# A change to a kernel

A Trainium2 kernel in Tile for eight cores. Each change is traced through the code before it is run; then its result is given, and at the end why.

## The inputs

From the reference program:

~~~python
D_MODEL = 1024
BATCH = 1
SEQ = 256
DEPTH = 2
GRID_W = 64
CTX_LEN = 256
QBLK = 128
EPS = 1e-6
NEG_INF = -1e30
ROPE_DIM = 64
ROPE_BASE = 10000.0
N_MOD = 9
FFN_DIM = 2816
FFN_RES = 0.5
N_BRANCH = 3
DIFF_D = 64
DIFF_HEADS = D_MODEL // (2 * DIFF_D)
DIFF_V = 2 * DIFF_D
WIN_HEAD_DIM = 64
WIN_Q_HEADS = D_MODEL // WIN_HEAD_DIM
WIN_KV_HEADS = WIN_Q_HEADS // 4
WIN_GROUP = WIN_Q_HEADS // WIN_KV_HEADS
WINDOW = 128
WIN_SCALE = WIN_HEAD_DIM ** -0.5
MLA_HEADS = D_MODEL // 128
MLA_Q_RANK = 384
MLA_KV_RANK = 256
MLA_NOPE = 128
MLA_ROPE = ROPE_DIM
MLA_V = 128
MLA_SCALE = (MLA_NOPE + MLA_ROPE) ** -0.5
MIX_SPLITS = (
    DIFF_HEADS * 2 * DIFF_D,
    DIFF_HEADS * 2 * DIFF_D,
    DIFF_HEADS * DIFF_V,
    WIN_Q_HEADS * WIN_HEAD_DIM,
    WIN_KV_HEADS * WIN_HEAD_DIM,
    WIN_KV_HEADS * WIN_HEAD_DIM,
    MLA_Q_RANK,
    MLA_KV_RANK,
    MLA_ROPE,
    N_BRANCH * D_MODEL,
)
MIX_IN = sum(MIX_SPLITS)
_drawn_inputs = setup_float32
def setup_float32(seed: int = 0) -> dict:
    key = jax.random.key(0)
    ks = jax.random.split(key, 19)
    nrm = lambda k, shape, scale: scale * jax.random.normal(k, shape, jnp.float32)
    return {
        'x': nrm(ks[0], (BATCH, SEQ, D_MODEL), 1.0),
        'c': nrm(ks[1], (BATCH, D_MODEL), 1.0),
        'ctx': nrm(ks[2], (BATCH, CTX_LEN, D_MODEL), 1.0),
        'c_ctx': nrm(ks[3], (D_MODEL,), 1.0),
        'ada_w': nrm(ks[4], (DEPTH, D_MODEL, N_MOD * D_MODEL), 0.3 * D_MODEL ** -0.5),
        'ada_b': nrm(ks[5], (DEPTH, N_MOD * D_MODEL), 0.02),
        'norm_g': 1.0 + nrm(ks[6], (DEPTH, 6, D_MODEL), 0.02),
        'ffn_w_in': nrm(ks[7], (DEPTH, 2, D_MODEL, 2 * FFN_DIM), D_MODEL ** -0.5),
        'ffn_w_out': nrm(ks[8], (DEPTH, 2, FFN_DIM, D_MODEL), FFN_DIM ** -0.5),
        'mix_w_in': nrm(ks[9], (DEPTH, D_MODEL, MIX_IN), D_MODEL ** -0.5),
        'diff_lambda': nrm(ks[10], (DEPTH, 4, DIFF_D), 0.1),
        'diff_subln_g': 1.0 + nrm(ks[11], (DEPTH, DIFF_V), 0.02),
        'win_sink': nrm(ks[12], (DEPTH, WIN_Q_HEADS), 0.5),
        'mla_q_norm_g': 1.0 + nrm(ks[13], (DEPTH, MLA_Q_RANK), 0.02),
        'mla_kv_norm_g': 1.0 + nrm(ks[14], (DEPTH, MLA_KV_RANK), 0.02),
        'mla_w_uq': nrm(ks[15], (DEPTH, MLA_Q_RANK, MLA_HEADS * (MLA_NOPE + MLA_ROPE)), MLA_Q_RANK ** -0.5),
        'mla_w_ukv': nrm(ks[16], (DEPTH, MLA_KV_RANK, MLA_HEADS * (MLA_NOPE + MLA_V)), MLA_KV_RANK ** -0.5),
        'branch_w': nrm(ks[17], (DEPTH, N_BRANCH, D_MODEL, D_MODEL), D_MODEL ** -0.5),
        'mix_w_out': nrm(ks[18], (DEPTH, D_MODEL, D_MODEL), D_MODEL ** -0.5),
    }
def setup_float32(seed=0):
    import zlib
    import numpy as np
    out = dict(_drawn_inputs(seed))
    spreads = {}
    factors = {'norm_g': 5.389,
     'diff_lambda': 5.383,
     'diff_subln_g': 8.0,
     'win_sink': 8.0,
     'mla_q_norm_g': 8.0,
     'mla_kv_norm_g': 8.0}
    for name, (base, spread) in spreads.items():
        noise = np.random.default_rng([zlib.crc32(name.encode()), seed]).standard_normal(out[name].shape)
        drawn = base * np.exp(spread * noise) if base else spread * noise
        out[name] = jnp.asarray(drawn.astype(out[name].dtype))
    for name, factor in factors.items():
        out[name] = (out[name] * factor).astype(out[name].dtype)
    return out
def setup_inputs():
    return {k: jnp.asarray(v).astype(jnp.bfloat16) for k, v in setup_float32(0).items()}
~~~

## The kernel

This version passes the check below. Parts that the changes do not touch are left out, as marked.

~~~python
import math
import numpy as np
import concourse.bass as bass
from concourse import mybir
BF = mybir.dt.bfloat16
F16 = mybir.dt.float16
F32 = mybir.dt.float32
AF = mybir.ActivationFunctionType
ALU = mybir.AluOpType
AX = mybir.AxisListType
ALL = ("core_a", "core_b", "hbm")
NCORE = 8
G8 = [list(range(8))]
D = 1024
KB = 8
EPS = 1e-6
FF = 352
MT = [(0, 128), (128, 128), (256, 96)]
def input_shard_spec():
    return {
        "x": (None, ALL, None),
        "ctx": (None, ALL, None),
        "mla_w_uq": (None, None, ALL),
        "mla_w_ukv": (None, None, ALL),
        "branch_w": (None, None, None, ALL),
    }
# ... lines 27 to 46 left out
SWAP = [i ^ 16 for i in range(32)]
def kernel(tc, ins, outs):
    nc = tc.nc
    from contextlib import ExitStack
    with ExitStack() as st:
        _body(tc, nc, ins, outs[0], st)
def _body(tc, nc, ins, out, st):
    V, S, GP = nc.vector, nc.scalar, nc.gpsimd
    def nosync(after, before):
        tc.add_manual_dep(
            after.ins, before.ins.name,
            mybir.DependencyInfo(mybir.DependencyClass.NoSync, mybir.DependencyReason.DATA), reason="order")
# ... lines 59 to 61 left out
        def _chain(cls, i):
            if cls.last is not None:
                nosync(i, cls.last)
            cls.last = i
            return i
        @classmethod
        def matmul(cls, *a, **k):
            return cls._chain(nc.tensor.matmul(*a, **k))
        @classmethod
        def transpose(cls, *a, **k):
            return cls._chain(nc.tensor.transpose(*a, **k))
    PE.last = None
    class After:
        def __init__(self, eng, ins):
            self.eng, self.first = eng, ins
        def __getattr__(self, name):
            def f(*a, **k):
                i = getattr(self.eng, name)(*a, **k)
                nosync(i, self.first)
                return i
            return f
# ... lines 83 to 88 left out
    tmp = st.enter_context(tc.sbuf_pool(name="tmp", bufs=2))
    pbig = st.enter_context(tc.psum_pool(name="pbig", bufs=4))
    ppj = st.enter_context(tc.psum_pool(name="ppj", bufs=2))
    ptp = st.enter_context(tc.psum_pool(name="ptp", bufs=1))
    pu = st.enter_context(tc.psum_pool(name="pu", bufs=1))
    sy = nc.sync
    sm0 = cst.tile([16, 128], BF, name="sm0")
    sy.dma_start(out=sm0[0:8, :], in_=ins["c"].rearrange("o (k p) -> (o k) p", p=128))
    idf = cst.tile([128, 128], F32, name="idf")
    S.dma_start(out=idf[:], in_=nc.inline_tensor(ident_np, name="c_ident")[:, :])
    S.dma_start(out=sm0[8:16, :], in_=ins["c_ctx"].rearrange("(k p) -> k p", p=128))
    xin = tmp.tile([64, D], BF, name="xin", tag="rpa2", bufs=1)
    S.dma_start(out=xin[0:32, :], in_=ins["x"][0, :, :])
    S.dma_start(out=xin[32:64, :], in_=ins["ctx"][0, :, :])
    S.preload_act_table_set("natural_log_exp_and_others")
    sm1 = cst.tile([96, 128], BF, name="sm1")
    sm2 = cst.tile([18, 128], BF, name="sm2")
    sm3 = cst.tile([12, 128], BF, name="sm3")
# ... lines 107 to 110 left out
    def wdma(o, i):
        ins_ = sy.dma_start(out=o, in_=i)
        if gate[0] is not None:
            tc.add_manual_dep(
                ins_.ins, gate[0].ins.name,
                mybir.DependencyInfo(mybir.DependencyClass.Sync, mybir.DependencyReason.DATA), reason="weight gate")
            gate[0] = None
        if len(whist) >= depth[0]:
            tc.add_manual_dep(
                ins_.ins, whist[-depth[0]].ins.name,
                mybir.DependencyInfo(mybir.DependencyClass.Sync, mybir.DependencyReason.DATA), reason="weight pacing")
        whist.append(ins_)
    def wdma_k(t, src, parts=2):
        n = 8 // parts
        for h in range(parts):
            wdma(t[:, n * h : n * h + n, :], src[:, n * h : n * h + n, :])
    def load_ada(l, b0, n, t):
        src = ins["ada_w"][l].rearrange("(k p) n -> p k n", p=128)
        wdma_k(t, src[:, :, bass.ds(pid * (n * 128) + b0 * 128, n * 128)], parts=2 if n < 6 else 4 if n < 9 else 8)
    ada0 = wp.tile([128, KB * 1216], BF, name="ada0", tag="wmix")
# ... lines 131 to 133 left out
    def load_bias(l, b0, n, r0):
        sy.dma_start(
            out=sm2[r0 : r0 + n, :],
            in_=ins["ada_b"][l, bass.ds(pid * (n * 128) + b0 * 128, n * 128)].rearrange("(i p) -> i p", p=128),
        )
# ... lines 139 to 141 left out
    S.dma_start(out=sm1[:], in_=ins["norm_g"].rearrange("l s (k p) -> (l s k) p", p=128))
    def load_ffn(l, f):
        n = 4 if (l, f) == (0, 0) else 2
        win = wp.tile([128, KB, 2, FF], BF, name=f"win{l}{f}", tag="win")
        src = ins["ffn_w_in"][l, f].rearrange("(k p) (h j) -> p k h j", p=128, h=2)
        for h in range(2):
            wdma_k(win[:, :, h, :], src[:, :, h, bass.ds(pid * FF, FF)], n)
        if (l, f) == (1, 1):
            return win, None
        wout = wp.tile([128, 3, D], BF, name=f"wout{l}{f}", tag="wout")
        for k, (m0, M) in enumerate(MT):
            wdma(wout[0:M, k, :], ins["ffn_w_out"][l, f, bass.ds(pid * FF + m0, M), :])
        return win, wout
    wlast = {}
    def load_last_pair(t, r):
        src = ins["ffn_w_out"][1, 1, r * FF : r * FF + 256, :]
        wdma(t, src.rearrange("(k p) n -> p k n", p=128))
        wlast[r, 0], wlast[r, 1] = t[:, 0, :], t[:, 1, :]
    def load_last_rest(t, r):
        wdma(t[0:96, :], ins["ffn_w_out"][1, 1, r * FF + 256 : r * FF + 352, :])
        wlast[r, 2] = t[0:96, :]
    def load_last_a():
        t = wp.tile([128, KB * 1216], BF, name="wlast_m", tag="wmix")[:, 0 : 9 * D].rearrange("p (k n) -> p k n", k=9)
        for r in range(4):
            load_last_pair(t[:, 2 * r : 2 * r + 2, :], r)
        load_last_rest(t[:, 8, :], 0)
    def load_last_b():
        depth[0] = 3
        for i in range(2):
            t = wp.tile([128, 3, D], BF, name=f"wlast_o{i}", tag="wout")
            load_last_pair(t[:, 0:2, :], 4 + i)
            load_last_rest(t[:, 2, :], 1 + i)
        t = wp.tile([128, KB, 2, FF], BF, name="wlast_i", tag="win")
        t = t[:].rearrange("p k h j -> p (k h j)")[:, 0 : 5 * D].rearrange("p (k n) -> p k n", k=5)
        load_last_pair(t[:, 0:2, :], 6)
        y = ap_.tile([128, 2, D], BF, name="wlast_y", tag="Y1", bufs=1)
# ... lines 178 to 180 left out
        y = ap_.tile([128, 2, D], BF, name="wlast_p", tag="P1", bufs=1)
# ... lines 182 to 189 left out
    cosT = cst.tile([128, 256], F32, name="cosT")
    wdma(o=cosT[:], i=nc.inline_tensor(cos_np, name="c_cos")[:, :])
    sinT = cst.tile([128, 256], F32, name="sinT")
    wdma(o=sinT[:], i=nc.inline_tensor(sin_np, name="c_sin")[:, :])
    maskT = cst.tile([128, 2, 128], F32, name="maskT")
    wdma(o=maskT[:], i=nc.inline_tensor(mask_np, name="c_mask")[:, :, :])
    oneh = cst.tile([128, 8], F32, name="oneh")
# ... lines 197 to 200 left out
    dl = cst.tile([128, 512], BF, name="dl")
    wdma(o=dl[:], i=ins["diff_lambda"].rearrange("l a d -> (l a d)").partition_broadcast(128))
    sink = cst.tile([128, 2, 2], BF, name="sink")
    for l in range(2):
        wdma(o=sink[:, l, :], i=ins["win_sink"][l, bass.ds(pid * 2, 2)].partition_broadcast(128))
    NW = 1216
    def load_mix(l):
        w = wp.tile([128, KB, NW], BF, name=f"wmix{l}", tag="wmix")
        src = ins["mix_w_in"][l].rearrange("(k p) n -> p k n", p=128)
        def ld(dst, width, base, off):
            wdma_k(w[:, :, dst : dst + width], src[:, :, bass.ds(off + base, width)])
# ... lines 212 to 219 left out
        uq = wp.tile([128, 3, 192], BF, name=f"uq{l}", tag="uq")
        wdma(uq[:], ins["mla_w_uq"][l].rearrange("(k p) n -> p k n", p=128))
        ukv = wp.tile([128, 2, 256], BF, name=f"ukv{l}", tag="ukv")
# ... lines 223 to 226 left out
    def load_mix2(l):
        bw = wp.tile([128, 3, KB, 128], BF, name=f"bw{l}", tag="bw", bufs=1)
        for b in range(3):
            wdma_k(bw[:, b, :, :], ins["branch_w"][l, b].rearrange("(k p) n -> p k n", p=128))
        wo = wp.tile([128, KB, D], BF, name=f"wo{l}", tag="wo", bufs=1)
        wdma_k(wo[:], ins["mix_w_out"][l].rearrange("(k p) n -> p k n", p=128), 4)
        return bw, wo
# ... lines 234 to 236 left out
    def batch_b():
        depth[0] = 2
        mixw2[0] = load_mix2(0)
        ffn_w[0, 1] = load_ffn(0, 1)
        adaw[1] = wp.tile([128, KB * 1216], BF, name="ada1", tag="wmix")[:, 0 : KB * 1152].rearrange(
            "p (k n) -> p k n", k=KB)
        load_ada(1, 0, 9, adaw[1])
        ffn_w[1, 0] = load_ffn(1, 0)
        depth[0] = 1
        mixw[1] = load_mix(1)
        depth[0] = 2
        load_last_a()
    def batch_c():
        mixw2[1] = load_mix2(1)
        ffn_w[1, 1] = load_ffn(1, 1)
    identh = cst.tile([128, 128], F16, name="identh")
    V.tensor_copy(identh[:], idf[:])
    identb = cst.tile([128, 128], BF, name="identb")
    V.tensor_copy(identb[:], idf[:])
    onesb = cst.tile([128, 128], BF, name="onesb")
    V.memset(onesb[:], 1.0)
    onesd = cst.tile([128, 128], BF, name="onesd")
    V.memset(onesd[:], 1.0 / D)
    onesf = cst.tile([128, 128], F32, name="onesf")
    V.memset(onesf[:], 1.0)
    p0 = ptp.tile([128, 16], BF, name="p0", tag="tp")
    PE.transpose(p0[:], sm0[:], identb[0:16, 0:16])
    cT = p0[:].rearrange("p (s k) -> p s k", s=2)
    th = tmp.tile([128, 2, KB], F32, name="th_c", tag="thc")
# ... lines 266 to 269 left out
    sc = tmp.tile([128, 2, KB], F32, name="sc", tag="scc")
    silu = cst.tile([128, 2, 2, KB], F16, name="silu")
# ... lines 272 to 275 left out
    def exchange(dst, src, stream, **kind):
        n0 = len(nc.cur_bb.bb.instructions)
        def new():
            return [
                i for i in nc.cur_bb.bb.instructions[n0:]
                if isinstance(i, mybir.InstRemoteDMABroadcastHostgenTriggerAnt)]
        with tc.collective(replica_groups=G8, shared_outs=[dst], sems=1, stream=stream) as cc:
            ready = new()
            if len(triggers) >= 2:
                for i in ready:
                    tc.add_manual_dep(
# ... lines 287 to 292 left out
    def ag(dst, src, pat="R p f -> S p R f", stream=None):
        exchange(dst, src, stream, repeat=pat)
    def a2a(dst, src, pat="R p S f -> S p R f", stream=None):
        exchange(dst, src, stream, rearrange=pat)
    mods = {}
    def ada_part(l, adat, m0, n, r0, pe_after=None, v_after=None):
        ps = ppj.tile([128, n, 4], F32, name=f"ada_ps{l}{m0}", tag="pj")
# ... lines 300 to 307 left out
        own = cst.tile([128, n, 2], F32, name=f"own{l}{m0}")
        hi = tmp.tile([128, n, 2], F32, name=f"adhi{l}{m0}", tag=f"adhi{m0}")
# ... lines 310 to 314 left out
        g = cst.tile([128, n * KB, 2], F32, name=f"mods{l}{m0}")
# ... lines 316 to 319 left out
    def mk_coef(l, which, parts="AG"):
        shift, scale, gate = 3 * which, 3 * which + 1, 3 * which + 2
        if "A" in parts:
            A = cst.tile([128, KB, 2], F32, name=f"A{l}{which}")
            V.scalar_tensor_tensor(
                A[:], mods[l, scale], 1.0,
                nT[:, l, 2 * which, :].unsqueeze(2).to_broadcast([128, KB, 2]), ALU.add, ALU.mult)
            coef[l, which] = (A, mods[l, shift], None)
        if "G" in parts:
            Gt = cst.tile([128, KB, 2], F32, name=f"G{l}{which}")
            V.scalar_tensor_tensor(
                Gt[:], mods[l, gate], 1.0 if which == 1 else 0.5,
                nT[:, l, 2 * which + 1, :].unsqueeze(2).to_broadcast([128, KB, 2]), ALU.mult, ALU.mult)
            coef[l, which] = coef[l, which][0:2] + (Gt,)
    epsT = cst.tile([128, 1], F32, name="epsT")
    V.memset(epsT[:], EPS)
    def rsqrt(src, shape, name):
        v = tmp.tile(shape, F32, name=name + "v", tag=f"rv{shape[1:]}")
        S.activation(v[:], src, AF.Ln, bias=epsT[:])
        r = tmp.tile(shape, F32, name=name + "r", tag=f"rr{shape[1:]}")
        S.activation(r[:], v[:], AF.Exp, scale=-0.5)
        return r
    def bc_t(a):
        return a.unsqueeze(2).to_broadcast([128, KB, 32])
    def bc_k(a):
        return a.unsqueeze(1).to_broadcast([128, KB, 32])
    def sumsq(src, nm):
        sq = tmp.tile([128, KB, 32], BF, name=nm + "sq", tag="sq")
        S.activation(sq[:], src, AF.Square)
        return sq
    def sumsq_mm(sq, nm):
        ps = ppj.tile([128, 32], F32, name=nm + "ss", tag="pj")
        for k in range(KB):
            PE.matmul(ps[:], lhsT=onesd[:], rhs=sq[:, k, :], start=(k == 0), stop=(k == KB - 1))
        return ps
    xres = {}
    hg_op = []
    def pre_norm(s, l, which, nm):
        xr = xres[s]
        sq = sumsq(xr[:], nm + "p")
        A, Sh, _ = coef[l, which]
        xa = tmp.tile([128, KB, 32], F32, name=nm + "xa", tag="xa")
        hg_op.append(V.tensor_tensor(xa[:], xr[:], bc_t(A[:, :, s]), ALU.mult))
        yield
        ss = sumsq_mm(sq, nm + "p")
        rs = rsqrt(ss[:], [128, 32], nm + "pr")
        V.tensor_tensor(xa[:], xa[:], bc_k(rs[:]), ALU.mult)
        hg_op.append(hgather(s, xa, Sh, nm))
    def hgather(s, xa, Sh, nm):
        g = ap_.tile([128, KB, 256], F16, name=nm + "hg", tag=f"hg{s}", bufs=1)
        hm = tmp.tile([128, KB, 32], F16, name=nm + "hm", tag="hm")
        gs = g[:].rearrange("p k (r t) -> p k r t", r=8)
        n = KB if s == 1 else 4
        for h in range(0, KB, n):
            k = slice(h, h + n)
            i = V.tensor_tensor(
                hm[:, k, :], xa[:, k, :], Sh[:, k, s].unsqueeze(2).to_broadcast([128, n, 32]), ALU.add)
            ag(gs[:, k], hm[:, k, :], "R p k t -> S p k R t", stream=f"g{s}{h}")
        hg[s] = g
        return i
    def post_norm(s, l, which, P, nm):
        if which == 1:
            Y = tmp.tile([128, 8, 32], F16, name=nm + "Y", tag=f"Mg{s}", bufs=1)
            a2a(Y[:], P[:].rearrange("p (s t) -> p s t", s=8), stream=f"y{s}")
            yield
            ps = ppj.tile([128, KB, 32], F32, name=nm + "ys", tag="pj")
# ... lines 386 to 390 left out
        else:
            Y = ap_.tile([128, 8, 256], F16, name=nm + "Y", tag=f"Y{s}", bufs=1)
            a2a(Y[:], P[:].rearrange("p s k t -> p s (k t)"), stream=f"y{s}")
            yield
            ps = ppj.tile([128, KB, 32], F32, name=nm + "ys", tag="pj")
# ... lines 396 to 401 left out
        yg = tmp.tile([128, KB, 32], F32, name=nm + "yg", tag="xa")
# ... lines 403 to 407 left out
        xn = ap_.tile([128, KB, 32], F32, name=nm + "xn", tag=f"xres{s}", bufs=2)
        V.tensor_tensor(xn[:], yg[:], xres[s][:], ALU.add)
        xres[s] = xn
    def post_pre(s, l, which, P, nm, nxt):
        yield from post_norm(s, l, which, P, nm)
        if nxt is not None:
            yield from pre_norm(s, l if nxt else l + 1, nxt, nm + "n")
    def run(g):
        for _ in g:
            pass
    def step(g, n=1):
        for _ in range(n):
            next(g, None)
    def evac_partial(psy, P, j):
        o = P[:, :, 2 * j : 2 * j + 2, :].rearrange("p s k t -> p k s t")
        i = psy[:].rearrange("p k (s t) -> p k s t", s=8)
        if j % 2 == 1:
            S.activation(o, i, AF.Copy)
        else:
            V.tensor_copy(o, i)
    class Ffn:
        def __init__(self, s, l, f, nm):
            self.s, self.nm = s, nm
            self.win, self.wout = ffn_w[l, f]
            self.z = tmp.tile([128, 3, 256], F16, name=nm + "z", tag=f"z{s}", bufs=1)
        def up(self, hg, mi):
            m0, M = MT[mi]
            nm = self.nm
            pa = ppj.tile([128, 256], F32, name=nm + f"a{mi}", tag="pj")
            pb = pbig.tile([128, 256], F32, name=nm + f"b{mi}", tag="big")
            for h, ps in ((0, pa), (1, pb)):
# ... lines 439 to 442 left out
                if h == 0:
                    a = tmp.tile([128, 256], F32, name=nm + f"ca{mi}", tag="ffa")
                    V.tensor_scalar(a[0:M, :], pa[0:M, :], -44.0, None, ALU.max)
                    e = tmp.tile([128, 256], F32, name=nm + f"e{mi}", tag="ffe")
                    S.activation(e[0:M, :], a[0:M, :], AF.Exp, scale=-1.0)
                    S.activation(e[0:M, :], e[0:M, :], AF.Ln, bias=1.0)
                    S.activation(e[0:M, :], e[0:M, :], AF.Exp, scale=-1.0)
                    yield
            V.tensor_tensor(a[0:M, :], a[0:M, :], pb[0:M, :], ALU.mult)
            self.v = V.tensor_tensor(self.z[0:M, mi, :], e[0:M, :], a[0:M, :], ALU.mult)
        def down(self):
            nm = self.nm
            P = self.P = ap_.tile([128, 8, KB, 32], F16, name=nm + "P", tag=f"P{self.s}", bufs=1)
            psy = []
            def mms(j, i, kt):
                mb = 2 * j + i
                K = MT[kt][1]
                PE.matmul(
                    psy[j][:, i, :], lhsT=self.wout[0:K, kt, mb * 128 : mb * 128 + 128], rhs=self.z[0:K, kt, :],
                    start=(kt == 0), stop=(kt == 2))
            def begin(j):
                psy.append(pbig.tile([128, 2, 256], F32, name=nm + f"y{j}", tag="big"))
                mms(j, 0, 0)
                mms(j, 0, 1)
            for j in range(3):
                begin(j)
            yield
            for j in range(4):
                if j == 3:
                    begin(j)
                mms(j, 0, 2)
                for kt in range(3):
                    mms(j, 1, kt)
                evac_partial(psy[j], P, j)
                yield
    def rope(dst, src, cs, sn, P, n, nm):
        c_ = cs.unsqueeze(1).to_broadcast([P, n, 256])
        s_ = sn.unsqueeze(1).to_broadcast([P, n, 256])
        sh = tmp.tile([128, n, 256], F32, name=nm + "sh", tag=f"rsh{n}", bufs=1)
        V.stream_shuffle(sh[0:P].rearrange("p n t -> p (n t)"), src.rearrange("p n t -> p (n t)"), SWAP)
        a = tmp.tile([128, n, 256], F32, name=nm + "ra", tag=f"rpa{n}", bufs=1)
        V.tensor_tensor(a[0:P], src, c_, ALU.mult)
        V.tensor_tensor(sh[0:P], sh[0:P], s_, ALU.mult)
        V.tensor_tensor(dst, a[0:P], sh[0:P], ALU.add)
    SC = 0.125
    MSC = (192.0) ** -0.5
    def mix(l, prev):
        last = l == 1
        w, uq, ukv = mixw[l]
        nm = f"m{l}"
        qs = [0] if last else [0, 1]
        def proj_to(o, s, c0, M=128):
            for k in range(KB):
                i = PE.matmul(o, lhsT=w[:, k, c0 : c0 + M], rhs=hg[s][:, k, :], start=(k == 0), stop=(k == KB - 1))
            return i
        def proj(s, c0, tagn):
            ps = ppj.tile([128, 256], F32, name=nm + tagn, tag="pj")
            proj_to(ps[:], s, c0)
            return ps
        L = {}
        after_dve = []
        def latent(s):
            ps = ppj.tile([128, 256], F32, name=nm + f"lat{s}", tag="pj")
            first = proj_to(ps[:], s, 512)
            if s == 0:
                gate[0] = first
                (batch_c if last else batch_b)()
            LPf = tmp.tile([128, 130], F32, name=nm + f"LP{s}", tag="LP")
            LP = LPf[:].bitcast(F16)
            sq = tmp.tile([128, 256], BF, name=nm + f"lsq{s}", tag="lsq")
            S.activation(sq[:], ps[:], AF.Square)
            yield
            pss = ppj.tile([128, 2], F32, name=nm + f"lss{s}", tag="pj")
            for tb in range(2):
                PE.matmul(pss[:, tb : tb + 1], lhsT=sq[:, tb * 128 : tb * 128 + 128], rhs=onesb[:, 0:1], start=True, stop=True)
            V.tensor_copy(LPf[:, 128:130], pss[:])
            if s == 0:
                rope(LP[:, 0:256].unsqueeze(1), ps[:].unsqueeze(1), cosL[:, l, :], sinL[:], 128, 1, nm + "lr")
            else:
                S.activation(LP[:, 0:256], ps[:], AF.Copy, scale=gown[:, l : l + 1])
            Lg = ap_.tile([128, 8, 130], F32, name=nm + f"L{s}", tag=f"L{s}", bufs=1)
            ag(Lg[:], LPf[:], stream="m")
            L[s] = (Lg[:].bitcast(F16), Lg[:, :, 128:130])
        DKQ = ap_.tile([128, 4, 256], F16, name=nm + "DKQ", tag="DKQ")
        WKQ = ap_.tile([128, 4, 256], F16, name=nm + "WKQ", tag="WKQ")
        KN = ap_.tile([128, 512], F16, name=nm + "KN", tag="KN")
        VD = ap_.tile([128, 4, 192], F16, name=nm + "VD", tag="VD")
        VM = ap_.tile([128, 4, 128], F16, name=nm + "VM", tag="VM")
        QN, QR, TG = {}, {}, {}
        def qk(s, T, cq, ck, tagn):
            ps = pbig.tile([128, 2, 256], F32, name=nm + tagn + str(s), tag="big")
            if s == 0:
                proj_to(ps[:, 0, :], 0, cq)
                proj_to(ps[:, 1, :], 0, ck)
                yield
                nonlocal V
                if after_dve:
                    V = After(nc.vector, after_dve[0])
                rope(T[:, 0:2, :], ps[:], cosT[:], sinT[:], 128, 2, nm + tagn)
                V = nc.vector
            else:
                proj_to(ps[:, 0, :], 1, ck)
                if 1 in qs:
                    proj_to(ps[:, 1, :], 1, cq)
                    S.activation(T[:, 2:4, :], ps[:], AF.Copy)
                else:
                    S.activation(T[:, 2, :], ps[:, 0, :], AF.Copy)
                yield
        def vals(s, tb):
            pv = ppj.tile([128, 256], F32, name=nm + f"v{s}{tb}", tag="pj")
            for k in range(KB):
                PE.matmul(
                    pv[:, 0:192], lhsT=hg[s][:, k, tb * 128 : tb * 128 + 128], rhs=w[:, k, 1024:1216],
                    start=(k == 0), stop=(k == KB - 1))
            S.activation(VD[:, 2 * s + tb, :], pv[:, 0:192], AF.Copy)
        def gate_(s, b):
            if b == 0:
                TG[s] = ap_.tile([128, 3, 256], F32, name=nm + f"TG{s}", tag=f"TG{s}")
            ps = proj(s, 640 + b * 128, f"g{s}{b}")
            a = TG[s][:, b, :]
            V.tensor_scalar(a, ps[:], -44.0, None, ALU.max)
            S.activation(a, a, AF.Exp, scale=-1.0)
            S.activation(a, a, AF.Ln, bias=1.0)
            S.activation(a, a, AF.Exp, scale=-1.0)
        rsq = {}
        pin, pin_act = [], []
        def mla_up(s):
            Lg, stat = L[s]
            sv = tmp.tile([128, 2, 2], F32, name=nm + f"sv{s}", tag="sv")
            i = V.tensor_tensor(sv[:, 0, :], stat[:, 0, :], stat[:, 1, :], ALU.add)
            if s == 0:
                nosync(i, hg_op[-1])
            V.tensor_tensor(sv[:, 1, :], stat[:, 3, :], stat[:, 4, :], ALU.add)
            V.tensor_tensor(sv[:, 0, :], sv[:, 0, :], stat[:, 2, :], ALU.add)
            pin.append(V.tensor_scalar(sv[:, 0, :], sv[:, 0, :], 256.0 / 384.0, None, ALU.mult))
            rs = tmp.tile([128, 4], F32, name=nm + f"lrs{s}", tag="lrs")
            S.activation(sv[:], sv[:], AF.Ln, bias=epsT[:], scale=1.0 / 256.0)
            pin_act.append(S.activation(rs[:], sv[:].rearrange("p a b -> p (a b)"), AF.Exp, scale=-0.5))
            if s in qs:
                rq = tmp.tile([128, 2], F32, name=nm + f"rq{s}", tag="rq")
                V.tensor_scalar(rq[:], rs[:, 0:2], MSC, None, ALU.mult)
                rsq[s] = rq
            dg = tmp.tile([128, 2, 128], F32, name=nm + f"dg{s}", tag="dg", bufs=1)
            i = V.tensor_tensor(
                dg[:], idf[:].unsqueeze(1).to_broadcast([128, 2, 128]),
                rs[:, 2:4].unsqueeze(2).to_broadcast([128, 2, 128]), ALU.mult)
            if s == 0:
                after_dve[:] = [i]
            yield
            psb = ppj.tile([128, 256], F32, name=nm + f"psb{s}", tag="pj")
            PE.matmul(psb[:], lhsT=onesf[:], rhs=dg[:].rearrange("p a b -> p (a b)"), start=True, stop=True)
            rb = tmp.tile([128, 256], F32, name=nm + f"rb{s}", tag="rb")
            V.tensor_copy(rb[:], psb[:])
            yield
            ps = ppj.tile([128, 256], F32, name=nm + f"kn{s}", tag="pj")
            for k in range(2):
                PE.matmul(ps[:], lhsT=ukv[:, k, 0:128], rhs=Lg[:, 3 + k, 0:256], start=(k == 0), stop=(k == 1))
            V.tensor_tensor(KN[:, s * 256 : s * 256 + 256], ps[:], rb[:], ALU.mult)
            if s in qs:
                yield
                ps = ppj.tile([128, 256], F32, name=nm + f"qr{s}", tag="pj")
                for k in range(3):
                    PE.matmul(ps[0:64, :], lhsT=uq[:, k, 128:192], rhs=Lg[:, k, 0:256], start=(k == 0), stop=(k == 2))
                QR[s] = ap_.tile([64, 256], F16, name=nm + f"QR{s}", tag=f"QR{s}")
                if s == 0:
                    rope(QR[s][:].unsqueeze(1), ps[0:64, :].unsqueeze(1), cosT[0:64, :], sinT[0:64, :], 64, 1, nm + "qrr")
                else:
                    S.activation(QR[s][:], ps[0:64, :], AF.Copy)
                yield
                ps = ppj.tile([128, 256], F32, name=nm + f"qn{s}", tag="pj")
                for k in range(3):
                    PE.matmul(ps[:], lhsT=uq[:, k, 0:128], rhs=Lg[:, k, 0:256], start=(k == 0), stop=(k == 2))
                QN[s] = ap_.tile([128, 256], F16, name=nm + f"QN{s}", tag=f"QN{s}")
                S.activation(QN[s][:], ps[:], AF.Copy)
            for tb in range(2):
                yield
                pv = ppj.tile([128, 256], F32, name=nm + f"vm{s}{tb}", tag="pj")
                for k in range(2):
                    PE.matmul(
                        pv[:, 0:128], lhsT=Lg[:, 3 + k, tb * 128 : tb * 128 + 128], rhs=ukv[:, k, 128:256],
                        start=(k == 0), stop=(k == 1))
                S.activation(VM[:, 2 * s + tb, :], pv[:, 0:128], AF.Copy, scale=rs[:, 2 + tb : 3 + tb])
        Yg = {}
        class Pair:
            def __init__(self, s, emits, scale, un, sink=False, light=False):
                self.light = light
                self.s, self.un, self.nk = s, un, 512 if s == 0 else 256
                nk = self.nk
                mx = tmp.tile([128, 2], F32, name=un + "mx", tag="mx", bufs=4)
                pss = []
                for c in range(2):
                    pss.append(pbig.tile([128, 512], F32, name=un + f"S{c}", tag="big"))
                rest = [emits[c](pss[c]) for c in range(2)]
                for c in range(2):
                    ps = pss[c]
                    if rest[c] is not None:
                        rest[c]()
                    i = V.reduce_max(mx[:, c : c + 1], ps[:, 0:nk], AX.X, negate=True)
                    while pin:
                        nosync(i, pin.pop())
                nb_ = tmp.tile([128, 2], F32, name=un + "nb", tag="nb", bufs=4)
                den = tmp.tile([128, 2], F32, name=un + "den", tag="den", bufs=4)
                sc = [scale, scale]
                if sink:
                    V.scalar_tensor_tensor(nb_[:], mx[:], scale, sinkn[:, l, :], ALU.mult, ALU.min)
                elif isinstance(scale, float):
                    V.tensor_scalar(nb_[:], mx[:], scale, None, ALU.mult)
                else:
                    V.tensor_tensor(nb_[:], mx[:], scale[:], ALU.mult)
                    sc = [scale[:, 0:1], scale[:, 1:2]]
                self.Pt = []
                for c in range(2):
                    Pt = tmp.tile([128, 512], F16, name=un + f"P{c}", tag="Pt", bufs=4)
                    i = S.activation(
                        Pt[:, 0:nk], pss[c][:, 0:nk], AF.Exp, bias=nb_[:, c : c + 1], scale=sc[c],
                        accum_out=den[:, c : c + 1])
                    while pin_act:
                        nosync(i, pin_act.pop())
                    self.Pt.append(Pt)
                if sink:
                    es = tmp.tile([128, 2], F32, name=un + "es", tag="es", bufs=2)
                    V.tensor_tensor(es[:], nb_[:], sinkf[:, l, :], ALU.add)
                    S.activation(es[:], es[:], AF.Exp)
                    V.tensor_tensor(den[:], den[:], es[:], ALU.add)
                self.rc = tmp.tile([128, 2], F32, name=un + "rc", tag="rc", bufs=4)
                V.reciprocal(self.rc[:], den[:])
            def turn(self):
                nb = self.nk // 128
                pT = ptp.tile([128, 2, 4, 128], F16, name=self.un + "pT", tag="tp")
                self.PT = []
                for c in range(2):
                    for b in range(nb):
                        PE.transpose(pT[:, c, b, :], self.Pt[c][:, b * 128 : b * 128 + 128], identh[:])
                for c in range(2):
                    T = tmp.tile([128, 4, 128], F16, name=self.un + f"PT{c}", tag="PT", bufs=4)
                    if c == 0 or self.light:
                        V.tensor_copy(T[:, 0:nb, :], pT[:, c, 0:nb, :])
                    else:
                        S.activation(T[:, 0:nb, :], pT[:, c, 0:nb, :], AF.Copy)
                    self.PT.append(T)
            def pv(self, c, U, Vt):
                nb = self.nk // 128
                b0 = 0 if self.s == 0 else 2
                for b in range(nb):
                    PE.matmul(U, lhsT=self.PT[c][:, b, :], rhs=Vt(b0 + b), start=(b == 0), stop=(b == nb - 1))
        def kq(s, T, r0, qb):
            q = T[r0 : r0 + 64, 0 if s == 0 else 3, qb * 128 : qb * 128 + 128]
            k = T[r0 : r0 + 64, 1:3, :] if s == 0 else T[r0 : r0 + 64, 2, :]
            return q, k.rearrange("p a t -> p (a t)") if s == 0 else k
        def gather(s, b, yh, gain=None):
            un = nm + f"y{s}{b}"
            pt = ppj.tile([128, 2, 128], F16, name=un + "yt", tag="pj")
            for qb in range(2):
                PE.transpose(pt[:, qb, :], yh[:, qb, :], identh[:])
            pay = tmp.tile([128, 256], F16, name=un + "pay", tag="pay")
            src = pt[:].rearrange("p a b -> p (a b)")
            if gain is None:
                S.activation(pay[:], src, AF.Copy)
            else:
                S.activation(pay[:], src, AF.Copy, scale=gain)
            Yt = ap_.tile([128, 8, 256], F16, name=nm + f"Yg{s}{b}", tag=["Y", "P", "hg"][b] + str(s), bufs=1)
            ag(Yt[:], pay[:], stream=f"h{s}{b}")
            Yg[s, b] = Yt
        class Diff:
            b = 0
            def __init__(self, s):
                self.s = s
                self.p = {}
                self.nq = 2
            def scores(self, qb):
                def emit(c):
                    def f(ps):
                        q, k = kq(self.s, DKQ, 64 * c, qb)
                        PE.matmul(ps[:, 0 : 512 if self.s == 0 else 256], lhsT=q, rhs=k, start=True, stop=True)
                    return f
                if qb == 0:
                    s = self.s
                    self.yu = tmp.tile([128, 2, 128], F32, name=nm + f"yu{s}", tag="yu")
                    self.ssq = tmp.tile([128, 2], F32, name=nm + f"ssq{s}", tag="ssq")
                self.p[qb] = Pair(self.s, [emit(0), emit(1)], SC, nm + f"d{self.s}{qb}")
                rc = self.p[qb].rc
                V.tensor_tensor(rc[:, 1:2], rc[:, 1:2], nlam[:, l : l + 1], ALU.mult)
            def turn(self, qb):
                self.p[qb].turn()
            def values(self, qb):
                if qb == 0:
                    self.U = pu.tile([128, 2, 2, 128], F32, name=nm + f"dU{self.s}", tag="u")
                U, yu, rc = self.U, self.yu, self.p[qb].rc
                for c in range(2):
                    self.p[qb].pv(c, U[:, qb, c, :], lambda b: VD[:, b, 0:128])
                V.tensor_scalar(yu[:, qb, :], U[:, qb, 0, :], rc[:, 0:1], None, ALU.mult)
                V.scalar_tensor_tensor(yu[:, qb, :], U[:, qb, 1, :], rc[:, 1:2], yu[:, qb, :], ALU.mult, ALU.add)
                jk = tmp.tile([128, 128], BF, name=nm + f"jk{self.s}{qb}", tag="jk")
                S.activation(jk[:], yu[:, qb, :], AF.Square, accum_out=self.ssq[:, qb : qb + 1])
                if qb == 1:
                    s = self.s
                    rs = tmp.tile([128, 2], F32, name=nm + f"drs{s}", tag="drs")
                    S.activation(rs[:], self.ssq[:], AF.Ln, bias=epsT[:], scale=1.0 / 128)
                    S.activation(rs[:], rs[:], AF.Exp, scale=-0.5)
                    self.yh = tmp.tile([128, 2, 128], F16, name=nm + f"yh{s}", tag="yh")
                    V.tensor_tensor(self.yh[:], yu[:], rs[:].unsqueeze(2).to_broadcast([128, 2, 128]), ALU.mult)
            def done(self):
                gather(self.s, 0, self.yh, sg[:, l : l + 1])
        class Win(Diff):
            b = 1
            def scores(self, qb):
                def emit(c):
                    def f(ps):
                        s = self.s
                        q, k = kq(s, WKQ, 64 * c, qb)
                        PE.matmul(ps[:, 0 : 512 if s == 0 else 256], lhsT=q, rhs=k, start=True, stop=(s == 1))
                        if s == 0:
                            o = 128 - qb * 128
                            return lambda: PE.matmul(
                                ps[:, o : o + 128], lhsT=identb[:], rhs=maskb[:, qb, :], start=False, stop=True)
                    return f
                self.p[qb] = Pair(self.s, [emit(0), emit(1)], SC, nm + f"w{self.s}{qb}", sink=True, light=True)
            def values(self, qb):
                s = self.s
                if qb == 0:
                    self.U = pu.tile([128, 2, 2, 64], F32, name=nm + f"wU{s}", tag="u")
                    self.yh = tmp.tile([128, 2, 2, 64], F16, name=nm + f"wyh{s}", tag="yh")
                for c in range(2):
                    self.p[qb].pv(c, self.U[:, qb, c, :], lambda b: VD[:, b, 128:192])
                V.tensor_tensor(
                    self.yh[:, qb], self.U[:, qb], self.p[qb].rc[:].unsqueeze(2).to_broadcast([128, 2, 64]), ALU.mult)
            def done(self):
                gather(self.s, 1, self.yh[:].rearrange("p a h d -> p a (h d)"))
        class Mla(Diff):
            b = 2
            def __init__(self, s):
                super().__init__(s)
                self.nq = 1
            def scores(self, _):
                s = self.s
                def emit(qb):
# ... lines 779 to 781 left out
                            PE.matmul(ps[:, 0:512], lhsT=QN[s][:, q0 : q0 + 128], rhs=KN[:, 0:512], start=True, stop=False)
                            for s2_ in range(2):
                                PE.matmul(
                                    ps[:, s2_ * 256 : s2_ * 256 + 256], lhsT=QR[s][:, q0 : q0 + 128],
                                    rhs=L[s2_][0][0:64, 5, 0:256], start=False, stop=(s2_ == 1))
                        else:
                            PE.matmul(ps[:, 0:256], lhsT=QN[s][:, q0 : q0 + 128], rhs=KN[:, 256:512], start=True, stop=False)
                            PE.matmul(
                                ps[:, 0:256], lhsT=QR[s][:, q0 : q0 + 128], rhs=L[1][0][0:64, 5, 0:256],
                                start=False, stop=True)
                    return f
                self.p[0] = Pair(s, [emit(0), emit(1)], rsq[s], nm + f"c{s}", light=True)
            def values(self, _):
                s = self.s
                U = pu.tile([128, 2, 128], F32, name=nm + f"cU{s}", tag="u")
                self.yh = tmp.tile([128, 2, 128], F16, name=nm + f"cyh{s}", tag="yh")
                for qb in range(2):
                    self.p[0].pv(qb, U[:, qb, :], lambda b: VM[:, b, :])
                rc = self.p[0].rc
                V.tensor_tensor(self.yh[:], U[:], rc[:].unsqueeze(2).to_broadcast([128, 2, 128]), ALU.mult)
            def done(self):
                gather(self.s, 2, self.yh)
        mg = {}
        def branch(s, b):
            bw, _ = mixw2[l]
            if b == 0:
                mg[s] = tmp.tile([128, 256], F32, name=nm + f"mg{s}", tag="mg")
            ps = ppj.tile([128, 256], F32, name=nm + f"br{s}{b}", tag="pj")
            for k in range(KB):
                PE.matmul(ps[:], lhsT=bw[:, b, k, :], rhs=Yg[s, b][:, k, :], start=(k == 0), stop=(k == KB - 1))
            if b == 0:
                V.tensor_tensor(mg[s][:], TG[s][:, b, :], ps[:], ALU.mult)
            else:
                t = tmp.tile([128, 256], F32, name=nm + f"mt{s}{b}", tag="mt")
                V.tensor_tensor(t[:], TG[s][:, b, :], ps[:], ALU.mult)
                o = mg[s]
                if b == 2:
                    o = tmp.tile([128, 256], F16, name=nm + f"mh{s}", tag="mh")
                V.tensor_tensor(o[:], mg[s][:], t[:], ALU.add)
                mg[s] = o if b == 2 else mg[s]
        up = {s: mla_up(s) for s in range(2)}
        lat = {s: latent(s) for s in range(2)}
        qkg = {("k", s): qk(s, DKQ, 0, 128, "dk") for s in range(2)}
        qkg.update({("w", s): qk(s, WKQ, 256, 384, "wk") for s in range(2)})
        unit = {}
        for s in qs:
            unit["D", s], unit["W", s], unit["M", s] = Diff(s), Win(s), Mla(s)
        post = {}
        def do(tok):
            c, a = tok[0], [int(x) for x in tok[1:] if x.isdigit()]
            if c == "P":
                step(prev)
                after_dve[:] = [hg_op[-1]]
            elif c == "l":
                step(lat[a[0]])
            elif c == "k":
                step(qkg["k", a[0]])
            elif c == "w":
                step(qkg["w", a[0]])
            elif c == "v":
                vals(a[0], a[1])
            elif c == "g":
                gate_(a[0], a[1])
            elif c == "u":
                step(up[a[0]])
            elif c == "b":
                branch(a[0], a[1])
            elif c == "x":
                if a[0] not in post:
                    post[a[0]] = post_pre(a[0], l, 1, mg[a[0]], f"l{l}pm{a[0]}", 2)
                step(post[a[0]])
            elif c == "L":
                load_last_b()
            elif c == "a":
                ada_part(1, adaw[1], 0, 9, 9)
            else:
                u = unit[tok[1], a[0]]
                if c == "E":
                    u.done()
                else:
                    {"A": u.scores, "B": u.turn, "C": u.values}[c](*a[1:])
        for tok in (ORDER1 if last else ORDER0).split():
            do(tok)
        if last:
            run(post[0])
            return None
        for q in range(3):
            mk_coef(1, q)
        return post[1]
    START = """
        l0 k0 P l0 v00 P k0 v01 w0 P u0 w0 g00 g01 u0 u0 u0 u0 u0 u0 k1 l1
    """
    ORDER0 = START + """
        AD00 v10 l1 w1 AD01 v11 BD00 u1 AW00 CD00 BD01 u1 u1 AW01 CD01 BW00 g02 u1 u1 AM00 CW00 ED0 BW01 u1 u1
        CW01 AD10 BM00 EW0 AD11 CM00 EM0 b00 BD10 AW10 g10 b01 CD10 BD11 b02 x0 AW11 g11 CD11 BW10 x0 ED1 AM10
        CW10 x0 BW11 CW11 x0 BM10 EW1 g12 CM10 EM1 a b10 b11 b12 x1
    """
    ORDER1 = START + """
        AD00 v10 l1 w1 AD01 v11 BD00 u1 AW00 CD00 BD01 u1 u1 AW01 L CD01 BW00 u1 u1 AM00 CW00 ED0 BW01 g02
        CW01 BM00 EW0 CM00 b00 EM0 b01 b02 x0
    """
    def ffn_stage(l, f, which, nxt, nm, prev=None):
        F = {s: Ffn(s, l, f, nm + str(s)) for s in range(2)}
        for mi in range(3):
            run(F[0].up(hg[0], mi))
            if prev is not None:
                step(prev)
        if prev is not None:
            run(prev)
        d = F[0].down()
        step(d)
        first = (l, f) == (0, 0)
        u = F[1].up(hg[1], 0)
        if first:
            step(u)
        run(d)
        p0 = post_pre(0, l, which, F[0].P, nm + "p0", nxt)
        step(p0)
        run(u)
        run(F[1].up(hg[1], 1))
        if first:
            ada_part(0, ada0b, 2, 7, 2)
            mk_coef(0, 0, "G")
        step(p0)
        u = F[1].up(hg[1], 2)
        step(u)
        if first:
            mk_coef(0, 1)
            mk_coef(0, 2)
        step(p0)
        step(u)
        d = F[1].down()
        step(d)
        run(p0)
        if first:
            late_consts(hg_op[-1])
        run(d)
        p1 = post_pre(1, l, which, F[1].P, nm + "p1", nxt)
        step(p1)
        return p1
    def warm(n):
        ps = pu.tile([128, 512], F32, name=f"warm{n}", tag="u")
        for i in range(n):
            PE.matmul(ps[:, 0:256], lhsT=identh[:], rhs=warmh[:], start=True, stop=True)
    warmh = cst.tile([128, 256], F16, name="warmh")
    GP.memset(warmh[:], 0.0)
    hg = {}
    xhat = {}
    def start_x():
        for h in range(2):
            pt = pbig.tile([128, 4, 64], BF, name=f"xt{h}", tag="big")
            for k in range(4):
                kk = h * 4 + k
                PE.transpose(pt[:, k, :], xin[:, kk * 128 : kk * 128 + 128], identb[0:64, 0:64])
            for s in range(2):
                V.tensor_copy(xres[s][:, 4 * h : 4 * h + 4, :], pt[:, :, 32 * s : 32 * s + 32])
    for s in range(2):
        xres[s] = ap_.tile([128, KB, 32], F32, name=f"xr0{s}", tag=f"xres{s}", bufs=2)
    start_x()
    p2 = pbig.tile([128, 18], BF, name="p2", tag="big")
    PE.transpose(p2[:], sm2[:], identb[0:18, 0:18])
    s2 = cst.tile([128, 18], F32, name="s2")
    V.tensor_copy(s2[:], p2[:])
    ada_part(0, ada0a, 0, 2, 0)
    p1 = pbig.tile([128, 96], BF, name="p1", tag="big")
    PE.transpose(p1[:], sm1[:], identb[0:96, 0:96])
    nT = cst.tile([128, 2, 6, KB], F32, name="nT")
    V.tensor_copy(nT[:].rearrange("p l s k -> p (l s k)"), p1[:])
    iss = {s: sumsq_mm(sumsq(xres[s][:], f"i{s}"), f"i{s}") for s in range(2)}
    def start_hat(s):
        rs = rsqrt(iss[s][:], [128, 32], f"i{s}")
        xhat[s] = tmp.tile([128, KB, 32], F32, name=f"xhat{s}", tag="xa")
        return V.tensor_tensor(xhat[s][:], xres[s][:], bc_k(rs[:]), ALU.mult)
    start_hat(0)
    mk_coef(0, 0, "A")
    started = None
    for s in range(2):
        if s == 1:
            nosync(start_hat(1), started)
        A, Sh, _ = coef[0, 0]
        V.tensor_tensor(xhat[s][:], xhat[s][:], bc_t(A[:, :, s]), ALU.mult)
        started = hgather(s, xhat[s], Sh, f"i{s}")
    warm(19)
    cosL = sinL = gown = nlam = sinkf = sinkn = sg = maskb = None
    def late_consts(after):
        nonlocal V, cosL, sinL, gown, nlam, sinkf, sinkn, sg, maskb
        V = After(nc.vector, after)
        p3 = pbig.tile([128, 12], BF, name="p3", tag="big")
        PE.transpose(p3[:], sm3[:], identb[0:12, 0:12])
        s3 = cst.tile([128, 12], F32, name="s3")
        V.tensor_copy(s3[:], p3[:])
        maskb = cst.tile([128, 2, 128], BF, name="maskb")
        V.tensor_copy(maskb[:], maskT[:])
        prod = tmp.tile([128, 2, 2, 64], F32, name="prod", tag="rpa1", bufs=1)
        dl5 = dl[:].rearrange("p (l a b d) -> p l a b d", l=2, a=2, b=2)
        V.tensor_tensor(prod[:], dl5[:, :, :, 0, :], dl5[:, :, :, 1, :], ALU.mult)
        lsum = cst.tile([128, 2, 2], F32, name="lsum")
        V.tensor_reduce(lsum[:], prod[:], AX.X, ALU.add)
        lexp = cst.tile([128, 2, 2], F32, name="lexp")
        S.activation(lexp[:], lsum[:], AF.Exp)
        nlam = cst.tile([128, 2], F32, name="nlam")
# ... lines 983 to 986 left out
        sinkf = cst.tile([128, 2, 2], F32, name="sinkf")
        V.tensor_copy(sinkf[:], sink[:])
        sinkn = cst.tile([128, 2, 2], F32, name="sinkn")
        V.tensor_scalar(sinkn[:], sink[:], -1.0, None, ALU.mult)
        gl = cst.tile([128, 2, 8], F32, name="gl")
# ... lines 992 to 995 left out
        gown = cst.tile([128, 2], F32, name="gown")
        V.tensor_reduce(gown[:], gl[:], AX.X, ALU.add)
        sg = cst.tile([128, 2], F32, name="sg")
        for l in range(2):
            V.tensor_scalar(sg[:, l : l + 1], s3[:, l : l + 1], 1.0 - linit[l], None, ALU.mult)
        cosL = cst.tile([128, 2, 256], F32, name="cosL")
# ... lines 1002 to 1004 left out
        sinL = cst.tile([128, 256], F32, name="sinL")
        V.tensor_scalar(sinL[:], sinT[:], oneh[:, 5:6], None, ALU.mult)
        V = nc.vector
# ... lines 1008 to 1012 left out
    xT = ap_.tile([128, D], F32, name="xT", tag="P0", bufs=1)
    for h in range(2):
        pt = pbig.tile([128, 4, 128], F32, name=f"fx{h}", tag="big")
# ... lines 1016 to 1019 left out
    F = Ffn(0, 1, 1, "l1b0")
    Zg = []
    for mi, (m0, M) in enumerate(MT):
        run(F.up(hg[0], mi))
        z = tmp.tile([128, 8, 32], F16, name=f"Zg{mi}", tag=["Mg0", "Mg1", "Zg"][mi], bufs=1)
        a2a(z[0:M], F.z[0:M, mi, :].rearrange("p (s t) -> p s t", s=8), stream=f"z{mi}")
        Zg.append(z)
    ps = ppj.tile([128, KB, 32], F32, name="lastY", tag="pj")
# ... lines 1028 to 1036 left out
    yg = tmp.tile([128, KB, 32], F32, name="lastyg", tag="xa")
    V.tensor_tensor(yg[:], ps[:], bc_t(Gt[:, :, 0]), ALU.mult)
    ss = ppj.tile([128, 1], F32, name="lastss", tag="pj")
    for k in range(KB):
        PE.matmul(ss[0:32, :], lhsT=sq[:, k, :], rhs=onesd[:, 0:1], start=(k == 0), stop=(k == KB - 1))
    rs = tmp.tile([32, 1], F32, name="lastrs")
    S.activation(rs[:], ss[0:32, :], AF.Ln, bias=epsT[0:32, :])
    S.activation(rs[:], rs[:], AF.Exp, scale=-0.5)
    xt = tmp.tile([32, D], BF, name="xt", tag="rsh2", bufs=1)
    Xw = wp.tile([128, KB * 1216], BF, name="Xg", tag="wmix")
    Xg = []
    for h in range(2):
        pt = pbig.tile([128, 4, 128], F32, name=f"ft{h}", tag="big")
# ... lines 1050 to 1062 left out
~~~

## The check

Each version is built for the chip and then run in the instruction-level simulator with its race detector on. The run must end, and the outputs must be finite and agree with the reference within bounds. A version can fail by a data race, a semaphore race, a deadlock, NaN or inf, wrong values, a read of memory that it has not written, or a refusal by the build. The simulator fills memory that was never written with NaN and refuses most reads of bytes that still belong to an earlier tile. Tile gives a tile its slot at its first write; tiles of one tag take their slots in the order in which the code first writes them, while other ready work may be reordered; a deadlock over slots is found when the kernel is built.

## Change 1, to the kernel above

~~~diff
--- before.py
+++ after.py
@@ -530,7 +530,8 @@
         VM = ap_.tile([128, 4, 128], F16, name=nm + "VM", tag="VM")
         QN, QR, TG = {}, {}, {}
         def qk(s, T, cq, ck, tagn):
-            ps = pbig.tile([128, 2, 256], F32, name=nm + tagn + str(s), tag="big")
+            pool, tag = (pbig, "big") if s == 0 else (ppj, "pj")
+            ps = pool.tile([128, 2, 256], F32, name=nm + tagn + str(s), tag=tag)
             if s == 0:
                 proj_to(ps[:, 0, :], 0, cq)
                 proj_to(ps[:, 1, :], 0, ck)
@@ -592,7 +593,7 @@
             psb = ppj.tile([128, 256], F32, name=nm + f"psb{s}", tag="pj")
             PE.matmul(psb[:], lhsT=onesf[:], rhs=dg[:].rearrange("p a b -> p (a b)"), start=True, stop=True)
             rb = tmp.tile([128, 256], F32, name=nm + f"rb{s}", tag="rb")
-            V.tensor_copy(rb[:], psb[:])
+            S.activation(rb[:], psb[:], AF.Copy)
             yield
             ps = ppj.tile([128, 256], F32, name=nm + f"kn{s}", tag="pj")
             for k in range(2):
@@ -675,7 +676,7 @@
                         PE.transpose(pT[:, c, b, :], self.Pt[c][:, b * 128 : b * 128 + 128], identh[:])
                 for c in range(2):
                     T = tmp.tile([128, 4, 128], F16, name=self.un + f"PT{c}", tag="PT", bufs=4)
-                    if c == 0 or self.light:
+                    if c == 0:
                         V.tensor_copy(T[:, 0:nb, :], pT[:, c, 0:nb, :])
                     else:
                         S.activation(T[:, 0:nb, :], pT[:, c, 0:nb, :], AF.Copy)
@@ -869,16 +870,16 @@
             mk_coef(1, q)
         return post[1]
     START = """
-        l0 k0 P l0 v00 P k0 v01 w0 P u0 w0 g00 g01 u0 u0 u0 u0 u0 u0 k1 l1
+        l0 k0 P l0 v00 P k0 v01 w0 P u0 w0 g00 g01 g02 k1 l1
     """
     ORDER0 = START + """
-        AD00 v10 l1 w1 AD01 v11 BD00 u1 AW00 CD00 BD01 u1 u1 AW01 CD01 BW00 g02 u1 u1 AM00 CW00 ED0 BW01 u1 u1
-        CW01 AD10 BM00 EW0 AD11 CM00 EM0 b00 BD10 AW10 g10 b01 CD10 BD11 b02 x0 AW11 g11 CD11 BW10 x0 ED1 AM10
-        CW10 x0 BW11 CW11 x0 BM10 EW1 g12 CM10 EM1 a b10 b11 b12 x1
+        AD00 w1 AD01 l1 u0 v10 u0 BD00 AW00 v11 CD00 u0 BD01 u1 AW01 u0 u0 u0 CD01 u1 BW00 u1 CW00 ED0 AM00 BW01 u1
+        CW01 EW0 u1 BM00 u1 u1 AD10 CM00 EM0 AD11 b00 BD10 AW10 b01 CD10 BD11 b02 x0 AW11 g10 CD11 BW10 AM10 x0 ED1
+        CW10 BW11 g11 x0 CW11 BM10 EW1 x0 g12 CM10 EM1 a b10 b11 b12 x1
     """
     ORDER1 = START + """
-        AD00 v10 l1 w1 AD01 v11 BD00 u1 AW00 CD00 BD01 u1 u1 AW01 L CD01 BW00 u1 u1 AM00 CW00 ED0 BW01 g02
-        CW01 BM00 EW0 CM00 b00 EM0 b01 b02 x0
+        AD00 w1 AD01 l1 u0 v10 u0 BD00 AW00 v11 CD00 u0 BD01 u1 AW01 L u0 u0 u0 CD01 u1 BW00 u1 CW00 ED0 AM00 BW01
+        u1 u1 CW01 EW0 BM00 b00 CM00 EM0 b01 b02 x0
     """
     def ffn_stage(l, f, which, nxt, nm, prev=None):
         F = {s: Ffn(s, l, f, nm + str(s)) for s in range(2)}
~~~

### Trace

1. Hunks in order.
   - `qk`: for `s == 1` the scores operand tile moves from `pbig`/`big` (4 bufs) to `ppj`/`pj` (2 bufs), shape [128,2,256] F32.
   - `mla_up`: the `rb` evacuation of `psb` moves from Vector to Scalar.
   - `turn`: the `c == 1` copy of `pT` goes to Scalar for Win and Mla too; `light` is now unread.
   - `START`: six `u0` leave, `g02` enters.
   - `ORDER0`, `ORDER1`: tokens, among them v1x, u0, u1, g1x, E, x0, are resequenced.

2. Size of the `pj` tile. 2·256·4 = 2048 bytes per partition, exactly one bank. PSUM slots are padded to a bank, so `pbig` 4 + `ppj` 2 + `ptp` 1 + `pu` 1 = 8 banks still. Two groups share the bank: `proj_to(ps[:, 0, :], 1, ck)` finishes its eight matmuls before the second starts with `start=True`. By the Trainium skill's PSUM rules `first_mm` clears bits and not data, so the finished half keeps its values. With layer 1 only `ps[:, 0, :]` is written, and only `ps[:, 0, :]` is read.

3. Can the two `pj` slots lock? `latent(1)` writes its `ps` at the first `l1` and reads it at the second. The new stretch is `l1 AD00 w1 AD01 l1`. First `l1`: slot X is held. `w1` takes Y, and `S.activation(T[:, 2:4, :], ps[:], AF.Copy)` frees it without needing PE. The second `l1` writes `lss1` in Y; X is freed by `S.activation(LP[:, 0:256], ps[:], ...)`, which does not need `lss1`. The old order had `v10` in that place, one tile as well. `k1` is before the first `l1` and frees in its own step. No wait here returns to a later PE instruction.

4. The other `pj` tile that may live over a yield is `ys` in `post_norm`, whose following lines are left out. New order between the second and third `x0`: `ED1` (tile `yt`) and `g11` (one proj tile), both released by Scalar or Vector at once. Could two neighbours instead of one lock? `START`, unchanged here, has `P l0 v00 P`: after `ys` come `lss0` and `v00`, also two, before the next step. Slots come from a free pool, so short tiles cycle through the other slot.

5. Count `u` steps. For `s in qs` a run of `mla_up` has segments: 1 stats and `dg`, 2 `psb`/`rb`, 3 `KN`, 4 `QR`, 5 `QN`, 6 and 7 `VM`. ORDER0 `u0`: START 1; after `l1` 2; after `v10` 3; after `CD00` 4; after `AW01` 5, 6, 7. Complete. `u1`: after BD01 1, CD01 2, BW00 3, BW01 4, EW0 5, BM00 6 and 7. Complete. In ORDER1 `u1` has five segments (stats, psb, KN, VM, VM): 1, 2, 3, then `u1 u1` before `CW01`. Complete.

6. Writers before readers.
   - `AM00` reads all of `KN`, `QN[0]`, `QR[0]`, `L[1]`: `u0` is done, and `u1` segment 3 comes after BW00, ahead of `CW00 ED0 AM00`.
   - `CM00` reads `VM[:, 0..3]`: ORDER0 `BM00 u1 u1 AD10 CM00`; ORDER1 `BW01 u1 u1 CW01 EW0 BM00 b00 CM00`. Written.
   - `AM10` needs `QN[1]`, `QR[1]`: segments 5 and 4, before EW0's neighbour `BM00`.
   - `CD00` reads `VD[:, 0..3]`: `v10` and `v11` both precede it.
   - `AD00` needs `DKQ` index 2 from `k1` in START; `AW00` comes after `w1`.
   - `b02` reads `TG[0][:, 2]`: `g02` is in START for both layers. `g10 g11 g12` all precede `b10`.

7. Single-slot tags.
   - `u`: CD00, CD01, CW00, CW01, CM00, CD10, CD11, CW10, CW11, CM10; no interleaving of users.
   - `dg`: `u0` segment 2 reads it before the first `u1` writes the next.
   - `rpa1`/`rsh1`: `u0` segment 4 comes after the rope of `l0`; nothing overlaps in need.
   - `hg0`: `Yg[0,2]` at EM0 overwrites `hg[0]`; its last reader is now `g02`, earlier than before. `hg1`: `EM1` follows `g12`, and `v11` is early. The `x0` that makes the new `hg[0]` follows `b02`.

8. Tags with four slots. `Pt` live count after each token: AD00 2, AD01 4, BD00 2, AW00 4, BD01 2, AW01 4, BW00 2, AM00 4, BW01 2, BM00 0; AD10 2, AD11 4, BD10 2, AW10 4, BD11 2, AW11 4, BW10 2, AM10 4, BW11 2, BM10 0. Never six. `PT`: each B is followed by its C before the next B, at most 2 live. `rc`: the most is three (D01, W00, W01; later W10, W11, M10). `lrs`, two slots: `rs` of s=0 lives to `u0` 7 while `u1` 1 takes the other. `yh`, two slots: D with W, then M after ED0.

9. Engine legality. Scalar reading F32 PSUM and writing F32 SBUF, and F16 PSUM to F16 SBUF, are forms the skill's PSUM table allows. Vector and Scalar now read one `pT` bank for light pairs as they did for Diff; a same-bank pair of two engines within a tensor is serialized by the framework. Values are unchanged by the choice of engine for these plain copies, F32 to F32 and F16 to F16.

10. Added ordering edges. `nosync(i, pin.pop())` puts a later `reduce_max` behind the earlier sums. Now `u1` 1 precedes `AW01`, so AW01 is held for `L[1]`; the gather of `L[1]` needs only `l1`, which needs nothing from AW01. `after_dve` is set by `u0` in START and read by `w0` there, both unmoved. All edges run forward in code order, so no cycle.

11. Exchange order. Stream `m` carries L0 and L1. Formerly PE read all of L0 before `lss1`; now `kn` and later reads of L0 come after L1 is started. Could L1's increments meet a wait for L0? The destinations `L0` and `L1` are separate tags, but the body of `exchange` is partly left out, as is its ordering by `triggers`, and the printed lines show no fault. `EW1` also now precedes the last `x0`, on different streams and identically on every core. Open, without a printed failure.

12. `L` in ORDER1 (`load_last_b` partly left out). Printed tiles use `wout`, `win`, `Y1`, `P1`; the moved `u0` and `u1` segments use none of these. `v10` and `v11` still precede it. The fourth `x0` count, 4 in ORDER0, is kept, so `hg[0]` is finished for the next stage.

13. Weighing. No missing writer, no oversubscribed tag and no illegal operand was found. The riskiest new access is the late PE read of `Lg` for s=0 after L1 is sent on the same stream; separate `tag=f"L{s}"` buffers protect the data, while the semaphore side lies partly in unseen lines. The second risk is `pj` pressure, closed by Scalar's immediate copy in `qk`. The forecast is that the version should pass.

Verdict before the run: it passes the check (chance of passing: 82 in 100).

### Result

The version passed the check.

## Why change 1 passed

A near version read memory that it had not written, or went out of bounds:

~~~text
concourse.bass_interp.WorkerFailure: Worker process crashed during simulation: 1 (exit code 1), 2 (exit code 1), 3 (exit code 1), 4 (exit code 1), 5 (exit code 1), 6 (exit code 1), 7 (exit code 1), 8 (exit code 1)
Worker 1 raised RuntimeError: Attempt to read data for sbuf tensor m0VM_764 (id: 108) accessed memory that's uninitialized
(The other workers' errors are in this exception's `raised`, and on stderr.)
~~~

From that version to this one:

~~~diff
--- before.py
+++ after.py
@@ -875,5 +875,5 @@
     ORDER0 = START + """
         AD00 w1 AD01 l1 u0 v10 u0 BD00 AW00 v11 CD00 u0 BD01 u1 AW01 u0 u0 u0 CD01 u1 BW00 u1 CW00 ED0 AM00 BW01 u1
-        CW01 EW0 u1 BM00 AD10 CM00 EM0 u1 u1 AD11 b00 BD10 AW10 b01 CD10 BD11 b02 x0 AW11 g10 CD11 BW10 AM10 x0 ED1
+        CW01 EW0 u1 BM00 u1 u1 AD10 CM00 EM0 AD11 b00 BD10 AW10 b01 CD10 BD11 b02 x0 AW11 g10 CD11 BW10 AM10 x0 ED1
         CW10 BW11 g11 x0 CW11 BM10 EW1 x0 g12 CM10 EM1 a b10 b11 b12 x1
     """
~~~

The place where a near order did break is the values of the first MLA unit. `CM00` runs `self.p[0].pv(qb, U[:, qb, :], lambda b: VM[:, b, :])` for s = 0, where `nk` is 512, so b runs over 0 to 3. `VM[:, 2]` and `VM[:, 3]` come from `mla_up(1)`, through `S.activation(VM[:, 2 * s + tb, :], ...)` in its last two segments, the sixth and seventh when 1 is in `qs`. In ORDER0 the five earlier `u1` stand after `BD01`, `CD01`, `BW00`, `BW01` and `EW0`. The line `CW01 EW0 u1 BM00 u1 u1 AD10 CM00 EM0` places numbers six and seven ahead of `CM00`.

The near version had `BM00 AD10 CM00 EM0 u1 u1`. There the code issues the reads of both slices before either write, and the message names the tensor: `m0VM_764` "accessed memory that's uninitialized". The rule comes from that message and the code: a read is not held for a write that the code issues after it, so the token order itself must put the writer first. ORDER1 needs only five `u1` segments, and `BW01 u1 u1 CW01 EW0 BM00 b00 CM00` completes them in time.

The trace in hindsight. The forecast was right. Steps 5 and 6 decided it: seven `u1` segments counted, and "`BM00 u1 u1 AD10 CM00`" closing all four `VM` indices.

Step 11 is false at "Formerly PE read all of L0 before `lss1`": `AM00` reads `L[s2_][0][0:64, 5, 0:256]` with `s2_` = 0, and in the old order too it came after the second `l1`. Step 13 takes its riskiest access from that step; the near run puts it at `VM`.

Steps 4, 11 and 12 leaned on lines left out of `post_norm`, `exchange` and `load_last_b`. The pass settles their doubts for the build and the simulator: neither the `pj` slots nor the `m` stream failed. It settles nothing about a chip.

To carry over. When an order of resumable emitters is reshuffled, count the segments of each generator and check that every slice a consumer reads, including slices written by the other stream's generator, has its writing segment earlier in the token list, in each order string separately.
